# A change to a kernel

A Trainium2 kernel in Tile. Each change is traced through the code before it is run; then its result is given, and at the end why.

## The inputs

From the reference program:

~~~python
D_MODEL = 1024
BATCH = 1
SEQ = 512
DEPTH = 1
D_MIX = 2 * D_MODEL
SSD_INNER = D_MIX // 2
SSD_HEAD_DIM = 64
SSD_HEADS = SSD_INNER // SSD_HEAD_DIM
SSD_GROUPS = 2
SSD_HEADS_PER_GROUP = SSD_HEADS // SSD_GROUPS
SSD_STATE = 128
CONV_WIDTH = 4
CONV_DIM = SSD_INNER + 2 * SSD_GROUPS * SSD_STATE
CHUNK = 128
POOL_WINDOWS = (2, 4, 8, 16)
POOL_WIDTH = D_MIX - SSD_INNER
POOL_GROUP_DIM = POOL_WIDTH // len(POOL_WINDOWS)
IN_PROJ_DIM = SSD_INNER + CONV_DIM + SSD_HEADS + POOL_WIDTH
MEM_LEN = 256
XATTN_HEADS = 4
XATTN_HEAD_DIM = D_MODEL // XATTN_HEADS
D_FF = int(math.ceil((8 * D_MODEL / 3) / 256) * 256)
EPS = 1e-6
kernel_name = "hybrid_ssd_pool_xattn_block"
_drawn_inputs = setup_inputs
def setup_inputs(seed: int = 0) -> dict:
    key = jax.random.key(seed)
    ks = iter(jax.random.split(key, 32))
    f32 = jnp.float32
    def nrm(shape, fan_in):
        return jax.random.normal(next(ks), shape, f32) * (fan_in ** -0.5)
    def gain(shape):
        return 1.0 + 0.02 * jax.random.normal(next(ks), shape, f32)
    L = DEPTH
    x = jax.random.normal(next(ks), (BATCH, SEQ, D_MODEL), f32)
    mem = jax.random.normal(next(ks), (BATCH, MEM_LEN, D_MODEL), f32)
    dt0 = jnp.exp(jax.random.uniform(next(ks), (L, SSD_HEADS), f32, math.log(1e-3), math.log(1e-1)))
    dt_bias = dt0 + jnp.log(-jnp.expm1(-dt0))
    a_log = jnp.log(jax.random.uniform(next(ks), (L, SSD_HEADS), f32, 1.0, 16.0))
    return {
        "x": x,
        "mem": mem,
        "mix_norm": gain((L, D_MODEL)),
        "w_in": nrm((L, D_MODEL, IN_PROJ_DIM), D_MODEL),
        "conv_w": nrm((L, CONV_WIDTH, CONV_DIM), CONV_WIDTH),
        "conv_b": 0.02 * jax.random.normal(next(ks), (L, CONV_DIM), f32),
        "dt_bias": dt_bias,
        "a_log": a_log,
        "d_skip": gain((L, SSD_HEADS)),
        "ssd_norm": gain((L, SSD_INNER)),
        "pool_w": nrm((L, len(POOL_WINDOWS), POOL_GROUP_DIM, POOL_GROUP_DIM), POOL_GROUP_DIM),
        "pool_scale": gain((L, POOL_WIDTH)),
        "w_out_mix": nrm((L, D_MIX, D_MODEL), D_MIX),
        "xattn_norm": gain((L, D_MODEL)),
        "mem_norm": gain((L, D_MODEL)),
        "w_q": nrm((L, D_MODEL, D_MODEL), D_MODEL),
        "w_kv": nrm((L, D_MODEL, 2 * D_MODEL), D_MODEL),
        "w_o": nrm((L, D_MODEL, D_MODEL), D_MODEL),
        "ffn_norm": gain((L, D_MODEL)),
        "w_gate_up": nrm((L, D_MODEL, 2 * D_FF), D_MODEL),
        "w_down": nrm((L, D_FF, D_MODEL), D_FF),
        "final_norm": gain((D_MODEL,)),
    }
def setup_inputs(seed=0):
    import zlib
    import numpy as np
    out = dict(_drawn_inputs(seed))
    spreads = {}
    factors = {'mix_norm': 2.97,
     'conv_b': 3.505,
     'd_skip': 188.158,
     'ssd_norm': 5.442,
     'pool_scale': 5.763,
     'xattn_norm': 8.0,
     'mem_norm': 8.0,
     'ffn_norm': 5.067,
     'final_norm': 20.563}
    for name, (base, spread) in spreads.items():
        noise = np.random.default_rng([zlib.crc32(name.encode()), seed]).standard_normal(out[name].shape)
        drawn = base * np.exp(spread * noise) if base else spread * noise
        out[name] = __import__('jax').numpy.asarray(drawn.astype(out[name].dtype))
    for name, factor in factors.items():
        out[name] = (out[name] * factor).astype(out[name].dtype)
    return out
~~~

## The kernel

This version passes the check below. Parts that the changes do not touch are left out, as marked.

~~~python
from contextlib import ExitStack
import concourse.bass as bass
import concourse.tile as tile
from concourse import mybir
from concourse._compat import with_exitstack
F32 = mybir.dt.float32
F32R = mybir.dt.float32r
AF = mybir.ActivationFunctionType
ALU = mybir.AluOpType
AX = mybir.AxisListType
P = 128
S = 512
DM = 1024
KT = DM // P
NC = 4
H = 16
MEM = 256
FF = 2816
JF = FF // P
EPS = 1e-6
WINDOWS = (2, 4, 8, 16)
V_MIX, V_MEM, V_XAT, V_FFN, V_SSD, V_PSC = 0, 8, 16, 24, 32, 40
V_CB, V_CW, V_FIN, V_DSK, V_DTB, V_ALOG, V_RC = 48, 60, 108, 116, 124, 125, 126
V_N = 142
XBC_ORDER = [8, 10, 0, 1, 2, 3, 9, 11, 4, 5, 6, 7]
@with_exitstack
def hybrid_block(ctx: ExitStack, tc: tile.TileContext, a: dict, out: bass.AP,
                 act_bufs=69, la=1, wb=(2, 5, 5), eng="", dact=(1,), raw_n=6, dbg=None):
    nc = tc.nc
    const = ctx.enter_context(tc.tile_pool(name="const", bufs=1))
    wraw = ctx.enter_context(tc.tile_pool(name="wraw", bufs=wb[0]))
    whi_p = ctx.enter_context(tc.tile_pool(name="whi", bufs=wb[1]))
    wlo_p = ctx.enter_context(tc.tile_pool(name="wlo", bufs=wb[2]))
    act = ctx.enter_context(tc.tile_pool(name="act", bufs=act_bufs))
    small = ctx.enter_context(tc.tile_pool(name="small", bufs=4))
    psum = ctx.enter_context(tc.tile_pool(name="psum", bufs=8, space=bass.MemoryType.PSUM))
    dram = ctx.enter_context(tc.tile_pool(name="dram", bufs=1, space=bass.MemoryType.DRAM))
    uid = [0]
    def nm(base):
        uid[0] += 1
        return f"{base}_{uid[0]}"
    def T(base, dt=F32, n=512):
        return act.tile([P, n], dt, tag="a", name=nm("t_" + base))
    def PS(base):
        return psum.tile([P, 512], F32, tag="ps", name=nm(base))
    def SM(base, shape, dt=F32):
        return small.tile(shape, dt, tag=base, name=nm(base))
    vec = const.tile([P, V_N], F32, name="vec")
    nc.sync.dma_start(vec, a["vecs"])
    def col(i, rows=None):
        return vec[:, i:i + 1] if rows is None else vec[rows, i:i + 1]
    eps = const.tile([P, 1], F32, name="eps")
    nc.vector.memset(eps, EPS)
    ones_f = const.tile([P, P], F32, name="ones_f")
    nc.vector.memset(ones_f, 1.0 / DM)
    ones = const.tile([P, P], F32R, name="ones")
    nc.vector.tensor_copy(ones, ones_f)
    ident = const.tile([P, P], F32, name="ident")
    nc.gpsimd.memset(ident, 0.0)
    nc.gpsimd.affine_select(out=ident, in_=ident, compare_op=ALU.not_equal, fill=1.0, base=0,
                            pattern=[[-1, P]], channel_multiplier=1)
    cmask = const.tile([P, P], F32, name="cmask")
    nc.gpsimd.memset(cmask, 1.0)
    nc.gpsimd.affine_select(out=cmask, in_=cmask, compare_op=ALU.is_ge, fill=0.0, base=0,
                            pattern=[[1, P]], channel_multiplier=-1)
    smask = T("smask")
    nc.gpsimd.memset(smask, 1.0)
    nc.gpsimd.memset(smask.rearrange("p (c l) -> p c l", l=P)[:, :, 0:1], 0.0)
    def mm3(ps, whi, wlo, xhi, xlo, start, stop):
        nc.tensor.matmul(ps, whi, xhi, start=start, stop=False)
        nc.tensor.matmul(ps, whi, xlo, start=False, stop=False)
        nc.tensor.matmul(ps, wlo, xhi, start=False, stop=stop)
    def proj(ps, w, xs, n=P):
        whi, wlo = w
        K = len(xs)
        for k in range(K):
            mm3(ps, whi[:, k * n:(k + 1) * n], wlo[:, k * n:(k + 1) * n],
                xs[k][0], xs[k][1], k == 0, k == K - 1)
    def split_into(hi, lo, src, scale=None):
        if scale is None:
            nc.scalar.copy(hi, src)
            nc.vector.tensor_tensor(out=lo, in0=src, in1=hi.bitcast(F32), op=ALU.subtract)
        else:
            nc.scalar.activation(hi, src, AF.Identity, scale=scale)
            nc.vector.scalar_tensor_tensor(out=lo, in0=src, scalar=scale, in1=hi.bitcast(F32),
                                           op0=ALU.mult, op1=ALU.subtract)
    def split(base, src, scale=None, n=512):
        hi, lo = T(base + "h", F32R, n), T(base + "l", F32R, n)
        split_into(hi, lo, src, scale)
        return hi, lo
    units = {}
    ready = {}
    def add_unit(key, ap, n):
        units[key] = (ap, n)
    def load_unit(key):
        ap, n = units[key]
        raw = wraw.tile([P, 1024], F32, tag="raw", name=nm("raw"))
        nc.sync.dma_start(raw[:, :n], ap)
        ready[key] = raw
    def split_unit(key):
        n = units[key][1]
        raw = ready[key]
        hi = whi_p.tile([P, 1024], F32R, tag="hi", name=nm("whi"))
        lo = wlo_p.tile([P, 1024], F32R, tag="lo", name=nm("wlo"))
        nc.scalar.copy(hi[:, :n], raw[:, :n])
        yield
        nc.vector.tensor_tensor(out=lo[:, :n], in0=raw[:, :n], in1=hi.bitcast(F32)[:, :n], op=ALU.subtract)
        ready[key] = (hi, lo)
        yield
    def drain(g):
        for _ in g:
            pass
    def need(*key):
        while key not in st:
            yield
    def splits(dsts, names, srcs, scale=None):
        out_ = []
        for (b, n), src in zip(names, srcs):
            hi = T(b + "h", F32R, n)
            if scale is None:
                nc.scalar.copy(hi, src)
            else:
                nc.scalar.activation(hi, src, AF.Identity, scale=scale)
            out_.append(hi)
        yield
        for key, (b, n), src, hi in zip(dsts, names, srcs, out_):
            lo = T(b + "l", F32R, n)
            if scale is None:
                nc.vector.tensor_tensor(out=lo, in0=src, in1=hi.bitcast(F32), op=ALU.subtract)
            else:
                nc.vector.scalar_tensor_tensor(out=lo, in0=src, scalar=scale, in1=hi.bitcast(F32),
                                               op0=ALU.mult, op1=ALU.subtract)
            st[key] = (hi, lo)
    wu = a["w_u"]
    add_unit("dt", a["w_dt"], KT * 96)
    idx = 0
    for name, cnt in (("xbc", 12), ("z", 8), ("v", 8), ("pw", 2), ("op", 8), ("os", 8),
                      ("k", 8), ("v2", 8), ("q", 8), ("o", 8), ("g", JF), ("u", JF)):
        for m in range(cnt):
            add_unit((name, m), wu[idx], 1024)
            idx += 1
    DS = ((0, 8), (8, 16), (16, 22))
    for m in range(8):
        for i, (k0, k1) in enumerate(DS):
            add_unit(("d", m, i), a["w_d"][m, :, k0 * P:k1 * P], (k1 - k0) * P)
    st = {}
    class Item:
        def __init__(self, mm=None, post=None, prep=None, keys=()):
            self.mm, self.post, self.prep, self.keys = mm, post, prep, list(keys)
    slots = []
    def slot(*items):
        slots.append([i for i in items if i is not None])
    class Rms:
        def __init__(self, base, acc, n=512, o=0):
            self.base, self.acc, self.n, self.o = base, acc, n, o
        def split(self):
            n = self.n
            yield from splits([("hl", self.base)], [(self.base + "a", n)], [st[self.acc][:, self.o:self.o + n]])
            self.hl = st["hl", self.base]
        def mm(self):
            n = self.n
            self.ps = PS(self.base)
            nc.tensor.matmul(self.ps[:, :n], ones, self.hl[0], start=True, stop=False)
            nc.tensor.matmul(self.ps[:, :n], ones, self.hl[1], start=False, stop=True)
        def post(self):
            n, base, ps = self.n, self.base, self.ps
            y = T(base + "y", n=n)
            nc.scalar.activation(y, ps[:, :n], AF.Ln, bias=eps)
            nc.scalar.activation(y, y, AF.Exp, scale=-0.5)
            yield
            t = T(base + "t", n=n)
            nc.vector.tensor_tensor(out=t, in0=y, in1=y, op=ALU.mult)
            nc.vector.scalar_tensor_tensor(out=t, in0=ps[:, :n], scalar=eps, in1=t, op0=ALU.add, op1=ALU.mult)
            nc.vector.tensor_scalar(out=t, in0=t, scalar1=-0.5, scalar2=1.5, op0=ALU.mult, op1=ALU.add)
            nc.vector.tensor_tensor(out=t, in0=y, in1=t, op=ALU.mult)
            st[base,] = t
    def sq_acc(name, src, first, n=512):
        if first:
            st[name] = T(name, n=n)
            nc.scalar.activation(st[name], src, AF.Square)
        else:
            sq = T("sq", n=n)
            nc.scalar.activation(sq, src, AF.Square)
            nc.vector.tensor_tensor(out=st[name], in0=st[name], in1=sq, op=ALU.add)
    def mul(base, in0, in1, n=512):
        t = T(base, n=n)
        nc.vector.tensor_tensor(out=t, in0=in0, in1=in1, op=ALU.mult)
        return t
    def hold(it, name):
        it.ps = PS(name)
        return it.ps
    rms1 = Rms("r1", "xacc")
    def i_start(its):
        it = Item(keys=["dt"] + [k for i in its[1:] for k in i.keys])
        def prep():
            xt = []
            for k in range(KT):
                t = T("x")
                (nc.scalar if k else nc.sync).dma_start(t, a["xT"][k * P:(k + 1) * P, :])
                xt.append(t)
                if k in (0, 2, 4):
                    load_unit(it.keys[k // 2])
            st["x"] = xt
            st["xg"] = []
            for k in range(KT):
                st["xg"].append(split("xg", xt[k], col(V_MIX + k)))
                if k < 3:
                    drain(split_unit(it.keys[k]))
                sq_acc("xacc", xt[k], k == 0)
            drain(rms1.split())
        def mm():
            pss = [hold(i, "s") for i in its]
            for k in range(KT):
                for ps, key, n in zip(pss, it.keys, (96, P, P)):
                    whi, wlo = ready[key]
                    mm3(ps[0:n, :], whi[:, k * n:(k + 1) * n], wlo[:, k * n:(k + 1) * n],
                        st["xg"][k][0], st["xg"][k][1], k == 0, k == KT - 1)
        it.prep, it.mm = prep, mm
        return it
    def i_norm():
        def prep():
            yield from need("r1")
            st["u"] = []
            for k in range(KT):
                x = st["x"][k]
                nc.vector.scalar_tensor_tensor(out=x, in0=x, scalar=col(V_MIX + k), in1=st["r1",],
                                               op0=ALU.mult, op1=ALU.mult)
                yield
                yield from splits([("u", k)], [("u", 512)], [x])
                st["u"].append(st["u", k])
                yield
        return Item(prep=prep)
    def i_dt():
        it = Item()
        def post():
            yield from need("r1")
            ps = it.ps
            r = st["r1",]
            R = slice(0, 96)
            bias = col(V_DTB, R)
            xr = T("dtx")
            nc.vector.tensor_tensor(out=xr[R], in0=ps[R], in1=r[R], op=ALU.mult)
            ax = T("dta")
            nc.scalar.activation(ax[R], xr[R], AF.Abs, bias=bias)
            nc.vector.tensor_scalar(out=xr[R], in0=xr[R], scalar1=bias, scalar2=0.0, op0=ALU.add, op1=ALU.max)
            e = T("dte")
            nc.scalar.activation(e[R], ax[R], AF.Exp, scale=-1.0)
            na = SM("na", [P, 1])
            nc.scalar.activation(na[R], col(V_ALOG, R), AF.Exp)
            yield
            u = T("dtu")
            nc.vector.tensor_scalar(out=u[R], in0=e[R], scalar1=1.0, scalar2=None, op0=ALU.add)
            l = T("dtl")
            nc.scalar.activation(l[R], u[R], AF.Ln)
            yield
            nc.vector.scalar_tensor_tensor(out=e[R], in0=u[R], scalar=1.0, in1=e[R],
                                           op0=ALU.subtract, op1=ALU.subtract)
            nc.vector.tensor_tensor(out=l[R], in0=l[R], in1=e[R], op=ALU.subtract)
            dt = T("dt")
            nc.vector.tensor_tensor(out=dt[R], in0=l[R], in1=xr[R], op=ALU.add)
            adt = T("adt")
            nc.vector.tensor_scalar(out=adt[R], in0=dt[R], scalar1=na[R], scalar2=-1.0, op0=ALU.mult, op1=ALU.mult)
            acs = T("acs")
            nc.vector.tensor_tensor_scan(acs[R], smask[R], adt[R], 0.0, ALU.mult, ALU.add)
            d_acs = dram.tile([H, S], F32, name="d_acs")
            d_last = dram.tile([H, NC], F32, name="d_last")
            last = SM("last", [P, NC])
            nc.vector.tensor_copy(last[R], acs[R].rearrange("p (c l) -> p c l", l=P)[:, :, P - 1])
            nc.sync.dma_start(d_acs, acs[32:48, :])
            nc.sync.dma_start(d_last, last[32:48, :])
            st["d_acs"] = d_acs
            dl = const.tile([P, H * NC], F32, name="dl")
            nc.sync.dma_start(dl, d_last.rearrange("h c -> (h c)").unsqueeze(0).broadcast_to([P, H * NC]))
            decb = const.tile([P, H, NC], F32, name="decb")
            yield
            Tt = T("Tt")
            nc.scalar.copy(Tt[0:32], dt[0:32])
            nc.scalar.copy(Tt[32:64], acs[32:64])
            ex = T("ex")
            for c in range(NC):
                cs = slice(c * P, (c + 1) * P)
                nc.scalar.activation(ex[64:96, cs], acs[64:96, cs], AF.Exp, scale=-1.0,
                                     bias=last[64:96, c:c + 1])
            nc.vector.tensor_tensor(out=Tt[64:96], in0=ex[64:96], in1=dt[64:96], op=ALU.mult)
            nc.scalar.activation(decb, dl.rearrange("p (h c) -> p h c", c=NC), AF.Exp)
            st["decb"] = decb
            st["Tt"] = Tt
        it.post = post
        return it
    def i_tok():
        it = Item()
        def mm():
            pt = hold(it, "tokT")
            for c in range(NC):
                nc.tensor.transpose(pt[:, c * 96:(c + 1) * 96], st["Tt"][0:96, c * P:(c + 1) * P],
                                    ident[0:96, 0:96])
        def post():
            tok = const.tile([P, NC, 96], F32, name="tok")
            nc.vector.tensor_copy(tok.rearrange("p c h -> p (c h)"), it.ps[:, 0:NC * 96])
            st["tok"] = tok
        it.mm, it.post = mm, post
        return it
    def i_xbc(i):
        m = XBC_ORDER[i]
        g = i // 6
        it = Item(keys=[("xbc", i)])
        def mm():
            proj(hold(it, "xbc"), ready[("xbc", i)], st["xg" if i < raw_n else "u"])
        def post():
            yield from need("r1")
            xr = mul("xr", it.ps, st["r1",]) if i < raw_n else it.ps
            y = T("cv")
            nc.scalar.activation(y, xr, AF.Identity, scale=col(V_CW + 3 * 12 + m), bias=col(V_CB + m))
            yield
            for s in (1, 2, 3):
                nc.vector.scalar_tensor_tensor(out=y[:, s:], in0=xr[:, :S - s],
                                               scalar=col(V_CW + (3 - s) * 12 + m),
                                               in1=y[:, s:], op0=ALU.mult, op1=ALU.add)
            nc.scalar.activation(y, y, AF.Silu)
            if i % 6 == 0:
                yield from splits([("B", g)], [("bt", 512)], [y])
                st["Bf", g] = y
            elif i % 6 == 1:
                yield from splits([("C", g)], [("ct", 512)], [y])
            else:
                st["xs", m] = y
            yield
        it.mm, it.post = mm, post
        return it
    def i_btm(g):
        it = Item()
        def mm():
            pt = hold(it, "btm")
            for c in range(NC):
                cs = slice(c * P, (c + 1) * P)
                nc.tensor.transpose(pt[:, cs], st["Bf", g][:, cs], ident)
        def post():
            yield from splits([("Bt", g)], [("btm", 512)], [it.ps])
        it.mm, it.post = mm, post
        return it
    def i_cb(g):
        it = Item()
        def mm():
            bh, bl = st["B", g]
            ch, cl = st["C", g]
            ps = hold(it, "cb")
            for c in range(NC):
                cs = slice(c * P, (c + 1) * P)
                mm3(ps[:, cs], bh[:, cs], bl[:, cs], ch[:, cs], cl[:, cs], True, True)
        def post():
            t = T("cbm")
            nc.vector.tensor_tensor(out=t.rearrange("p (c l) -> p c l", l=P),
                                    in0=it.ps.rearrange("p (c l) -> p c l", l=P),
                                    in1=cmask.unsqueeze(1).broadcast_to([P, NC, P]), op=ALU.mult)
            st["cbm", g] = t
        it.mm, it.post = mm, post
        return it
    def i_tokens(g, c):
        it = Item()
        cs = slice(c * P, (c + 1) * P)
        def mm():
            pt = hold(it, "xst")
            for i in range(4):
                nc.tensor.transpose(pt[:, i * P:(i + 1) * P], st["xs", 4 * g + i][:, cs], ident)
        def post():
            tok = st["tok"]
            pv = it.ps.rearrange("p (h d) -> p h d", d=64)
            keys = [("xc", g, c), ("xd", g, c)][:1 if c == NC - 1 else 2]
            srcs = []
            for key, off in zip(keys, (0, 64)):
                t = T(key[0])
                w = tok[:, c, off + 8 * g:off + 8 * g + 8].unsqueeze(2).broadcast_to([P, 8, 64])
                nc.vector.tensor_tensor(out=t.rearrange("p (h d) -> p h d", d=64), in0=pv, in1=w, op=ALU.mult)
                srcs.append(t)
            yield
            yield from splits(keys, [(k[0], 512) for k in keys], srcs)
        it.mm, it.post = mm, post
        return it
    def i_states(g, c):
        it = Item()
        cs = slice(c * P, (c + 1) * P)
        def mm():
            bh, bl = st["Bt", g]
            xh, xl = st["xd", g, c]
            mm3(hold(it, "st"), bh[:, cs], bl[:, cs], xh, xl, True, True)
        def post():
            f = T("prev")
            if c == 0:
                nc.scalar.copy(f, it.ps)
            else:
                d = st["decb"][:, 8 * g:8 * g + 8, c:c + 1].broadcast_to([P, 8, 64])
                nc.vector.tensor_tensor(out=f.rearrange("p (h d) -> p h d", d=64),
                                        in0=st["pf", g].rearrange("p (h d) -> p h d", d=64), in1=d, op=ALU.mult)
                nc.vector.tensor_tensor(out=f, in0=f, in1=it.ps, op=ALU.add)
            st["pf", g] = f
            yield
            yield from splits([("pr", g, c + 1)], [("pr", 512)], [f])
        it.mm, it.post = mm, post
        return it
    def load_abc(j):
        ts_ = []
        for q in range(2):
            t = T("abc")
            nc.sync.dma_start(t, st["d_acs"][2 * j + q:2 * j + q + 1, :].broadcast_to([P, S]))
            ts_.append(t)
        st["abc", j] = ts_
    def i_pair(j, load=None):
        g, i = j // 4, j % 4
        it = Item()
        js = slice(i * P, (i + 1) * P)
        def prep():
            tok = st["tok"]
            if load is not None:
                load_abc(load)
            mh = act.tile([P, NC, 2, P], F32R, tag="m", name=nm("mh"), bufs=2)
            ml = act.tile([P, NC, 2, P], F32R, tag="m2", name=nm("ml"), bufs=2)
            E = T("E", n=384)
            Ds = []
            for q in range(2):
                h = 2 * j + q
                abc = st["abc", j][q]
                D = T("D")
                Ds.append(D)
                for c in range(NC):
                    cs = slice(c * P, (c + 1) * P)
                    if q in dact:
                        nc.scalar.activation(D[:, cs], abc[:, cs], AF.Relu, scale=-1.0,
                                             bias=tok[:, c, 32 + h:33 + h])
                    else:
                        nc.vector.tensor_scalar(out=D[:, cs], in0=abc[:, cs], scalar1=tok[:, c, 32 + h:33 + h],
                                                scalar2=0.0, op0=ALU.subtract, op1=ALU.min)
            yield
            for q in range(2):
                rows = slice(64 * q, 64 * q + 64)
                nc.scalar.activation(E[rows], st["abc", j][q][rows, P:], AF.Exp)
                nc.scalar.activation(Ds[q], Ds[q], AF.Exp, scale=-1.0 if q in dact else 1.0)
                yield
            for q in range(2):
                nc.vector.tensor_tensor(out=Ds[q], in0=Ds[q], in1=st["cbm", g], op=ALU.mult)
                yield
            Mv = [D.rearrange("p (c l) -> p c l", l=P) for D in Ds]
            for q in range(2):
                nc.scalar.copy(mh[:, :, q, :], Mv[q])
                yield
            for q in range(2):
                nc.vector.tensor_tensor(out=ml[:, :, q, :], in0=Mv[q], in1=mh.bitcast(F32)[:, :, q, :],
                                        op=ALU.subtract)
                yield
            it.mh, it.ml, it.E = mh, ml, E
        def mm():
            mh, ml = it.mh, it.ml
            ch, cl = st["C", g]
            it.po = PS("yo")
            for c in range(1, NC):
                ph, pl = st["pr", g, c]
                cs = slice(c * P, (c + 1) * P)
                mm3(it.po[:, (c - 1) * P:c * P], ph[:, js], pl[:, js], ch[:, cs], cl[:, cs], True, True)
            it.pd = []
            for b in range(2):
                pd = PS("yd")
                it.pd.append(pd)
                for c in (2 * b, 2 * b + 1):
                    xh, xl = st["xc", g, c]
                    mm3(pd[:, (c % 2) * 256:(c % 2) * 256 + 256], xh[:, js], xl[:, js],
                        mh[:, c].rearrange("p q l -> p (q l)"), ml[:, c].rearrange("p q l -> p (q l)"), True, True)
        def post():
            y = T("y")
            xs = st["xs", j]
            for b in range(2):
                bs = slice(b * 256, b * 256 + 256)
                for q in range(2):
                    rows = slice(64 * q, 64 * q + 64)
                    nc.vector.scalar_tensor_tensor(
                        out=y[rows, bs].rearrange("p (c l) -> p c l", l=P),
                        in0=xs[rows, bs].rearrange("p (c l) -> p c l", l=P),
                        scalar=col(V_DSK + j, rows),
                        in1=it.pd[b][rows].rearrange("p (c q l) -> p c q l", q=2, l=P)[:, :, q, :],
                        op0=ALU.mult, op1=ALU.add)
                    yield
            nc.vector.tensor_tensor(out=it.E, in0=it.po[:, 0:384], in1=it.E, op=ALU.mult)
            nc.vector.tensor_tensor(out=y[:, P:], in0=y[:, P:], in1=it.E, op=ALU.add)
            st["y", j] = y
        it.prep, it.mm, it.post = prep, mm, post
        return it
    def i_z(j):
        it = Item(keys=[("z", j)])
        def mm():
            proj(hold(it, "z"), ready[("z", j)], st["u"])
        def post():
            z = T("z")
            nc.scalar.activation(z, it.ps, AF.Silu)
            st["z", j] = z
        it.mm, it.post = mm, post
        return it
    def i_gate(*js):
        def prep():
            for j in js:
                yield from need("y", j)
                yield from need("z", j)
                y = st["y", j]
                nc.vector.tensor_tensor(out=y, in0=y, in1=st["z", j], op=ALU.mult)
                yield
                yield from splits([("yg", j)], [("yg", 512)], [y], col(V_SSD + j))
                sq_acc("yacc", y, j == 0)
                yield
        return Item(prep=prep)
    def i_v(m):
        it = Item(keys=[("v", m)])
        def mm():
            proj(hold(it, "v"), ready[("v", m)], st["u"])
        def post():
            v = T("v")
            nc.scalar.copy(v, it.ps)
            w = WINDOWS[m // 2]
            cur = v
            k = 1
            while k < w:
                nx = T("vs")
                nc.vector.tensor_tensor(out=nx[:, k:], in0=cur[:, k:], in1=cur[:, :S - k], op=ALU.add)
                nc.scalar.copy(nx[:, :k], cur[:, :k])
                cur = nx
                k *= 2
                yield
            d = T("vd")
            nc.vector.scalar_tensor_tensor(out=d[:, w - 1:], in0=cur[:, w - 1:], scalar=1.0 / w, in1=v[:, w - 1:],
                                           op0=ALU.mult, op1=ALU.subtract)
            nc.vector.tensor_tensor(out=d[:, :w - 1], in0=cur[:, :w - 1], in1=vec[:, V_RC:V_RC + w - 1], op=ALU.mult)
            nc.vector.tensor_tensor(out=d[:, :w - 1], in0=d[:, :w - 1], in1=v[:, :w - 1], op=ALU.subtract)
            yield
            yield from splits([("pd", m)], [("pd", 512)], [d])
        it.mm, it.post = mm, post
        return it
    def i_pool(g):
        it = Item(keys=[("pw", g // 2)] if g % 2 == 0 else [])
        def mm():
            wh, wl = ready[("pw", g // 2)]
            it.ps = []
            for dt in range(2):
                ps = PS("po")
                it.ps.append(ps)
                for kt in range(2):
                    o = (g % 2) * 512 + kt * 256 + dt * P
                    xh, xl = st["pd", 2 * g + kt]
                    mm3(ps, wh[:, o:o + P], wl[:, o:o + P], xh, xl, kt == 0, kt == 1)
        def post():
            for dt in range(2):
                m = 2 * g + dt
                yield from splits([("pg", m)], [("pg", 512)], [it.ps[dt]], col(V_PSC + m))
                yield
        it.mm, it.post = mm, post
        return it
    def i_op(m):
        it = Item(keys=[("op", m)])
        def prep():
            it.x = T("x2")
            nc.sync.dma_start(it.x, a["xT"][m * P:(m + 1) * P, :])
        def mm():
            proj(hold(it, "op"), ready[("op", m)], [st["pg", k] for k in range(8)])
        def post():
            nc.vector.tensor_tensor(out=it.x, in0=it.x, in1=it.ps, op=ALU.add)
            st["hp", m] = it.x
        it.prep, it.mm, it.post = prep, mm, post
        return it
# ... lines 564 to 568 left out
    def i_os(m):
        it = Item(keys=[("os", m)])
        def mm():
            proj(hold(it, "os"), ready[("os", m)], [st["yg", k] for k in range(8)])
        def post():
            t = mul("ot", it.ps, st["ry",])
            h = st["hp", m]
            nc.vector.tensor_tensor(out=h, in0=h, in1=t, op=ALU.add)
            st["h1", m] = h
            yield
            yield from splits([("hg", m)], [("hg", 512)], [h], col(V_XAT + m))
            sq_acc("hacc", h, m == 0)
            if m == 7:
                yield from rms2.split()
        it.mm, it.post = mm, post
        return it
    def i_memld():
        def prep():
            st["mem"] = []
            for k in range(KT):
                mt = T("mem", n=MEM)
                nc.sync.dma_start(mt, a["memT"][k * P:(k + 1) * P, :])
                sq_acc("macc", mt, k == 0, n=MEM)
                st["mem"].append(mt)
                yield
            yield from rmsm.split()
        return Item(prep=prep)
    def i_mem():
        it = Item()
        def post():
            yield from rmsm.post()
            st["mn"] = []
            for k in range(KT):
                mt = st["mem"][k]
                nc.vector.scalar_tensor_tensor(out=mt, in0=mt, scalar=col(V_MEM + k), in1=st["rm",],
                                               op0=ALU.mult, op1=ALU.mult)
                hl = T("mn", F32R)
                split_into(hl[:, 0:MEM], hl[:, MEM:], mt)
                yield
                st["mn"].append((hl[:, 0:MEM], hl[:, MEM:]))
        it.mm, it.post = rmsm.mm, post
        return it
    def i_k(h):
        it = Item(keys=[("k", 2 * h), ("k", 2 * h + 1)])
        def mm():
            ps = hold(it, "k")
            for d in range(2):
                proj(ps[:, d * MEM:(d + 1) * MEM], ready[("k", 2 * h + d)], st["mn"])
        def post():
            yield from splits([("kT", h)], [("kT", 512)], [it.ps])
        it.mm, it.post = mm, post
        return it
    def i_v2(half):
        it = Item(keys=[("v2", half * 4 + i) for i in range(4)])
        def mm():
            it.ps = [PS("v2") for _ in range(2)]
            for k in range(KT):
                wh, wl = ready[("v2", half * 4 + k // 2)]
                o = (k % 2) * 512
                for mt in range(2):
                    mh, ml = st["mn"][k]
                    ms = slice(mt * P, (mt + 1) * P)
                    mm3(it.ps[mt], mh[:, ms], ml[:, ms], wh[:, o:o + 512], wl[:, o:o + 512], k == 0, k == KT - 1)
        def post():
            yield from splits([("V", mt, half) for mt in range(2)], [("V", 512)] * 2, it.ps)
        it.mm, it.post = mm, post
        return it
    def i_q(m):
        it = Item(keys=[("q", m)])
        def mm():
            proj(hold(it, "q"), ready[("q", m)], [st["hg", k] for k in range(8)])
        def post():
            yield from splits([("q", m)], [("q", 512)], [it.ps])
        it.mm, it.post = mm, post
        return it
    def i_r2t():
        it = Item()
        def mm():
            pt = hold(it, "r2t")
            for c in range(NC):
                nc.tensor.transpose(pt[:, c * P:(c + 1) * P], st["r2",][:, c * P:(c + 1) * P], ident)
        def post():
            s = SM("r2s", [P, NC])
            nc.vector.tensor_scalar(out=s, in0=it.ps.rearrange("p (c l) -> p c l", l=P)[:, :, 0],
                                    scalar1=1.0 / 16.0, scalar2=None, op0=ALU.mult)
            st["r2s",] = s
        it.mm, it.post = mm, post
        return it
    def i_score(h):
        it = Item()
        def mm():
            kh, kl = st["kT", h]
            it.ps = []
            for b in range(2):
                ps = PS("sc")
                it.ps.append(ps)
                for c in (2 * b, 2 * b + 1):
                    cs = slice(c * P, (c + 1) * P)
                    for d in range(2):
                        qh, ql = st["q", 2 * h + d]
                        ds_ = slice(d * MEM, (d + 1) * MEM)
                        mm3(ps[:, (c % 2) * MEM:(c % 2) * MEM + MEM], qh[:, cs], ql[:, cs],
                            kh[:, ds_], kl[:, ds_], d == 0, d == 1)
        def post():
            yield from need("r2s")
            sc = st["r2s",]
            st["p", h] = []
            for b in range(2):
                pv = it.ps[b].rearrange("p (c m) -> p c m", m=MEM)
                mx = SM("mx", [P, 2])
                nc.vector.tensor_reduce(out=mx, in_=pv, axis=AX.X, op=ALU.max)
                nb = SM("nb", [P, 2])
                nc.vector.scalar_tensor_tensor(out=nb, in0=mx, scalar=-1.0, in1=sc[:, 2 * b:2 * b + 2],
                                               op0=ALU.mult, op1=ALU.mult)
                ssum = SM("ssum", [P, 2])
                p = T("p")
                for ci in range(2):
                    nc.scalar.activation(p[:, ci * MEM:(ci + 1) * MEM], pv[:, ci, :], AF.Exp,
                                         scale=sc[:, 2 * b + ci:2 * b + ci + 1], bias=nb[:, ci:ci + 1],
                                         accum_out=ssum[:, ci:ci + 1])
                yield
                rs = SM("rs", [P, 2])
                nc.vector.reciprocal(rs, ssum)
                for ci in range(2):
                    nc.vector.tensor_scalar(out=p[:, ci * MEM:(ci + 1) * MEM], in0=p[:, ci * MEM:(ci + 1) * MEM],
                                            scalar1=rs[:, ci:ci + 1], scalar2=None, op0=ALU.mult)
                st["p", h].append(p)
        it.mm, it.post = mm, post
        return it
    def i_ptr(h):
        it = Item()
        def mm():
            it.ps = [PS("pT") for _ in range(2)]
            for mt in range(2):
                for c in range(NC):
                    o = (c % 2) * MEM + mt * P
                    nc.tensor.transpose(it.ps[mt][:, c * P:(c + 1) * P], st["p", h][c // 2][:, o:o + P], ident)
        def post():
            yield from splits([("P", h, mt) for mt in range(2)], [("P", 512)] * 2, it.ps)
        it.mm, it.post = mm, post
        return it
    def i_pv(h):
        it = Item()
        def mm():
            it.ps = []
            for d in range(2):
                ps = PS("o")
                it.ps.append(ps)
                o = (h % 2) * 256 + d * P
                for mt in range(2):
                    vh, vl = st["V", mt, h // 2]
                    xh, xl = st["P", h, mt]
                    mm3(ps, vh[:, o:o + P], vl[:, o:o + P], xh, xl, mt == 0, mt == 1)
        def post():
            yield from splits([("o", 2 * h + d) for d in range(2)], [("o", 512)] * 2, it.ps)
        it.mm, it.post = mm, post
        return it
    def i_o(m):
        it = Item(keys=[("o", m)])
        def mm():
            proj(hold(it, "wo"), ready[("o", m)], [st["o", k] for k in range(8)])
        def post():
            h = st["h1", m]
            nc.vector.tensor_tensor(out=h, in0=h, in1=it.ps, op=ALU.add)
            yield
            yield from splits([("fg", m)], [("fg", 512)], [h], col(V_FFN + m))
            sq_acc("h2acc", h, m == 0)
            if m == 7:
                yield from rms3.split()
        it.mm, it.post = mm, post
        return it
    def i_ff(j):
        it = Item(keys=[("g", j), ("u", j)])
        def mm():
            xs = [st["fg", k] for k in range(8)]
            it.pg = PS("g")
            proj(it.pg, ready[("g", j)], xs)
            it.pu = PS("u")
            proj(it.pu, ready[("u", j)], xs)
        def post():
            yield from need("r3")
            g = mul("g", it.pg, st["r3",])
            nc.scalar.activation(g, g, AF.Silu)
            u = mul("u", it.pu, st["r3",])
            yield
            nc.vector.tensor_tensor(out=u, in0=u, in1=g, op=ALU.mult)
            yield
            yield from splits([("ff", j)], [("ff", 512)], [u])
        it.mm, it.post = mm, post
        return it
    def i_down(m, half=None, ks=(0, JF)):
        it = Item(keys=[("d", m, i) for i in range(3)] if not half and ks[0] == 0 else [])
        cs = slice(0, S) if half is None else slice(256 * half, 256 * half + 256)
        last = ks[1] == JF
        def mm():
            if ks[0] == 0:
                st["dps", half] = PS("d")
            ps = st["dps", half][:, cs]
            for i, (k0, k1) in enumerate(DS):
                wh, wl = ready[("d", m, i)]
                for k in range(max(k0, ks[0]), min(k1, ks[1])):
                    o = slice((k - k0) * P, (k - k0 + 1) * P)
                    xh, xl = st["ff", k]
                    mm3(ps, wh[:, o], wl[:, o], xh[:, cs], xl[:, cs], k == 0, k == JF - 1)
        def post():
            h = st["h1", m][:, cs]
            nc.vector.tensor_tensor(out=h, in0=h, in1=st["dps", half][:, cs], op=ALU.add)
            if m == 0:
                st["h3acc"] = T("h3acc")
                nc.scalar.activation(st["h3acc"], h, AF.Square)
            else:
                sq = T("sq")
                nc.scalar.activation(sq[:, cs], h, AF.Square)
                acc = st["h3acc"][:, cs]
                nc.vector.tensor_tensor(out=acc, in0=acc, in1=sq[:, cs], op=ALU.add)
            if half is not None:
                yield from rms4[half].split()
            nc.scalar.activation(h, h, AF.Identity, scale=col(V_FIN + m))
        it.mm = mm
        it.post = post if last else None
        return it
    def i_final(half):
        cs = slice(256 * half, 256 * half + 256)
        def post():
            yield from rms4[half].post()
            r = st["r4" + "ab"[half],]
            for q in range(4):
                o = T("out").rearrange("p (m t) -> p m t", m=2)
                for i in range(2):
                    nc.vector.tensor_tensor(out=o[:, i, :], in0=st["h1", 2 * q + i][:, cs], in1=r, op=ALU.mult)
                nc.sync.dma_start(out[2 * q * P:(2 * q + 2) * P, cs].rearrange("(m p) t -> p m t", p=P), o)
                yield
        return Item(mm=rms4[half].mm, post=post)
    def rm(r):
        return Item(mm=r.mm, post=r.post)
# ... lines 804 to 806 left out
    for x in (x0, x1):
        x.mm, x.keys = None, []
    slot(i_xbc(2), dt, x0, x1)
    slots[0] += [Item(post=dt.post), Item(post=x0.post), Item(post=x1.post)]
    slots[1] = slots[1][:1]
# ... lines 812 to 814 left out
    F = [i_xbc(i) for i in range(6, 12)] + [i_z(j) for j in range(6)]
    F += [i_v(0), i_v(1), i_v(2), i_v(3), i_pool(0), i_v(4), i_v(5), i_pool(1), i_v(6), i_v(7), i_pool(2),
          i_z(6), i_z(7), i_pool(3)] + [i_op(m) for m in range(8)]
    A = [[i_cb(0), i_tok()], [i_tokens(0, 0), Item(prep=lambda: load_abc(0))], [i_tokens(0, 1)],
# ... lines 819 to 828 left out
        fi += take
    for m in range(8):
        slot(i_os(m), i_memld() if m == 0 else None, i_mem() if m == 3 else None)
    slot(i_k(0))
    slot(i_k(1), rm(rms2))
    slot(i_k(2))
    slot(i_k(3), i_r2t())
    slot(i_q(0))
    slot(i_q(1))
    slot(i_q(2))
    slot(i_q(3), i_score(0))
    slot(i_q(4))
    slot(i_q(5), i_score(1), i_ptr(0))
    slot(i_q(6))
    slot(i_q(7), i_score(2), i_ptr(1))
    slot(i_v2(0))
    slot(i_score(3), i_ptr(2), i_pv(0))
    slot(i_v2(1))
    slot(i_ptr(3), i_pv(1), i_pv(2))
    slot(i_pv(3))
    for m in range(8):
        slot(i_o(m))
    for j in range(JF):
        slot(i_ff(j), rm(rms3) if j == 0 else None)
    for m in range(7):
        slot(i_down(m))
    slot(i_down(7, 0))
    slot(i_down(7, 1, (0, 11)), i_final(0))
    slot(i_down(7, 1, (11, JF)))
    slot(i_final(1))
    plan = []
    need_ = []
    for sl in slots:
        for it in sl:
            plan.extend(it.keys)
        need_.append(len(plan))
    plan = plan[1:]
    lpos = spos = 0
    def advance(t):
        nonlocal lpos, spos
        want = need_[min(t, len(slots) - 1)] - 1
        while spos < want:
            while lpos < min(spos + wb[0] - 1, len(plan)):
                load_unit(plan[lpos])
                lpos += 1
            yield from split_unit(plan[spos])
            spos += 1
    def start(sl, phase):
        gens = []
        for it in sl:
            fn = getattr(it, phase)
            if fn is not None:
                gens.append((fn.__qualname__.split(".")[-3] + "." + phase, fn))
        return gens
    def run(fns):
        live = []
        for name, fn in fns:
            live.append((name, fn, None))
        first = True
        while live:
            nxt = []
            for name, fn, g in live:
                done = False
                if first:
                    g = fn()
                    if g is None:
                        done = True
                if not done:
                    try:
                        next(g)
                    except StopIteration:
                        done = True
                if dbg is not None:
                    dbg(nc, name, (), st)
                if not done:
                    nxt.append((name, fn, g))
            first = False
            live = nxt
    engs = {"p": mybir.EngineType.PE, "a": mybir.EngineType.Activation, "d": mybir.EngineType.DVE, "s": mybir.EngineType.SP}
    with tc.manual_schedule(engines={engs[e] for e in eng}) if eng else ExitStack():
        with tc.manual_schedule(engines={engs[e] for e in "ads" if e not in eng}):
            run(start(slots[0], "prep"))
        for t in range(len(slots) + 1):
# ... lines 912 to 916 left out
            t_ = t
            work.append(("weights", lambda: advance(t_ + la)))
            run(work)
            if t < len(slots):
                for name, fn in start(slots[t], "mm"):
                    fn()
                    if dbg is not None:
                        dbg(nc, name, (), st)
def _pack(inp):
    import numpy as np
# ... lines 927 to 931 left out
    def mtile(w, m):
        k = w.shape[0] // P
        return w[:, m * P:(m + 1) * P].reshape(k, P, P).transpose(1, 0, 2).reshape(P, k * P)
# ... lines 935 to 950 left out
    u += [mtile(g["w_o"], m) for m in range(8)]
    u += [mtile(g["w_gate_up"][:, :FF], m) for m in range(JF)]
    u += [mtile(g["w_gate_up"][:, FF:], m) for m in range(JF)]
    w_u = np.stack([f(t) for t in u])
    w_d = np.stack([f(mtile(g["w_down"], m)) for m in range(8)])
# ... lines 956 to 960 left out
    def put(o, v):
        n = v.shape[-1] // P
        vecs[:, o:o + n] = v.reshape(n, P).T
# ... lines 964 to 979 left out
def kernel(**inputs):
# ... lines 981 to 985 left out
    aps = {k: nc.dram_tensor(k, v.shape, mybir.dt.from_np(v.dtype), kind="ExternalInput").ap()
           for k, v in arrays.items()}
    out = nc.dram_tensor("outT", (DM, S), F32, kind="ExternalOutput").ap()
# ... lines 989 to 993 left out
~~~

## The check

Each version is built for the chip and then run in the instruction-level simulator with its race detector on. The run must end, and the outputs must be finite and agree with the reference within bounds. A version can fail by a data race, a semaphore race, a deadlock, NaN or inf, wrong values, a read of memory that it has not written, or a refusal by the build. The simulator fills memory that was never written with NaN and refuses most reads of bytes that still belong to an earlier tile. Tile gives a tile its slot at its first write; tiles of one tag take their slots in the order in which the code first writes them, while other ready work may be reordered; a deadlock over slots is found when the kernel is built. The race detector takes semaphore waits and drains, with what follows from them, as order. Queue order serves between TensorE's matmuls and transposes, except in the row-tile case below; on another engine it does not order a compute instruction's write after an earlier compute instruction's read, whatever the distance. It also counts as data races, when nothing orders them, two engines on one PSUM bank and 32-partition quadrant, reads included; two matmuls from different row tiles of one tiling mode into one bank and quadrant; and two Pool instructions in which different Q7 cores both read or both write the same 16 partitions, the cores being counted from each operand's start partition. A wait on an engine's compute instruction covers its earlier compute instructions. Most reads of SBUF or PSUM bytes last written under another tensor's name are refused, padding included.

## Change 1, to the kernel above

~~~diff
--- before.py
+++ after.py
@@ -25,7 +25,7 @@
 XBC_ORDER = [8, 10, 0, 1, 2, 3, 9, 11, 4, 5, 6, 7]
 @with_exitstack
 def hybrid_block(ctx: ExitStack, tc: tile.TileContext, a: dict, out: bass.AP,
-                 act_bufs=69, la=1, wb=(2, 5, 5), eng="", dact=(1,), raw_n=6, dbg=None):
+                 act_bufs=68, la=1, wb=(3, 4, 5), eng="", dact=(1,), raw_n=6, dbg=None):
     nc = tc.nc
     const = ctx.enter_context(tc.tile_pool(name="const", bufs=1))
     wraw = ctx.enter_context(tc.tile_pool(name="wraw", bufs=wb[0]))
@@ -33,7 +33,7 @@
     wlo_p = ctx.enter_context(tc.tile_pool(name="wlo", bufs=wb[2]))
     act = ctx.enter_context(tc.tile_pool(name="act", bufs=act_bufs))
     small = ctx.enter_context(tc.tile_pool(name="small", bufs=4))
-    psum = ctx.enter_context(tc.tile_pool(name="psum", bufs=8, space=bass.MemoryType.PSUM))
+    psum = ctx.enter_context(tc.tile_pool(name="psum", bufs=6, space=bass.MemoryType.PSUM))
     dram = ctx.enter_context(tc.tile_pool(name="dram", bufs=1, space=bass.MemoryType.DRAM))
     uid = [0]
     def nm(base):
@@ -107,6 +107,10 @@
         nc.vector.tensor_tensor(out=lo[:, :n], in0=raw[:, :n], in1=hi.bitcast(F32)[:, :n], op=ALU.subtract)
         ready[key] = (hi, lo)
         yield
+    def after(later, earlier):
+        tc.add_manual_dep(later.ins, earlier.ins.name,
+                          mybir.DependencyInfo(mybir.DependencyClass.NoSync, mybir.DependencyReason.DATA),
+                          reason="activation table order")
     def drain(g):
         for _ in g:
             pass
@@ -155,8 +159,14 @@
             self.base, self.acc, self.n, self.o = base, acc, n, o
         def split(self):
             n = self.n
-            yield from splits([("hl", self.base)], [(self.base + "a", n)], [st[self.acc][:, self.o:self.o + n]])
-            self.hl = st["hl", self.base]
+            src = st[self.acc][:, self.o:self.o + n]
+            hi, lo = T(self.base + "h", F32R, n), T(self.base + "l", F32R, n)
+            cp = nc.scalar.copy(hi, src)
+            self.pre = nc.scalar.preload_act_table_set("natural_log_exp_and_others")
+            after(self.pre, cp)
+            yield
+            nc.vector.tensor_tensor(out=lo, in0=src, in1=hi.bitcast(F32), op=ALU.subtract)
+            self.hl = (hi, lo)
         def mm(self):
             n = self.n
             self.ps = PS(self.base)
@@ -165,7 +175,8 @@
         def post(self):
             n, base, ps = self.n, self.base, self.ps
             y = T(base + "y", n=n)
-            nc.scalar.activation(y, ps[:, :n], AF.Ln, bias=eps)
+            ln = nc.scalar.activation(y, ps[:, :n], AF.Ln, bias=eps)
+            after(ln, self.pre)
             nc.scalar.activation(y, y, AF.Exp, scale=-0.5)
             yield
             t = T(base + "t", n=n)
@@ -196,10 +207,10 @@
             xt = []
             for k in range(KT):
                 t = T("x")
-                (nc.scalar if k else nc.sync).dma_start(t, a["xT"][k * P:(k + 1) * P, :])
+                nc.sync.dma_start(t, a["xT"][k * P:(k + 1) * P, :])
                 xt.append(t)
-                if k in (0, 2, 4):
-                    load_unit(it.keys[k // 2])
+                if k in (0, 1, 4):
+                    load_unit(it.keys[(0, 1, 1, 1, 2)[k]])
             st["x"] = xt
             st["xg"] = []
             for k in range(KT):
@@ -403,7 +414,12 @@
             t = T("abc")
             nc.sync.dma_start(t, st["d_acs"][2 * j + q:2 * j + q + 1, :].broadcast_to([P, S]))
             ts_.append(t)
+        E = T("E", n=384)
+        for q in range(2):
+            nc.sync.dma_start(E[64 * q:64 * q + 64, :],
+                              st["d_acs"][2 * j + q:2 * j + q + 1, P:].broadcast_to([64, S - P]))
         st["abc", j] = ts_
+        st["E", j] = E
     def i_pair(j, load=None):
         g, i = j // 4, j % 4
         it = Item()
@@ -414,7 +430,7 @@
                 load_abc(load)
             mh = act.tile([P, NC, 2, P], F32R, tag="m", name=nm("mh"), bufs=2)
             ml = act.tile([P, NC, 2, P], F32R, tag="m2", name=nm("ml"), bufs=2)
-            E = T("E", n=384)
+            E = st["E", j]
             Ds = []
             for q in range(2):
                 h = 2 * j + q
@@ -430,9 +446,8 @@
                         nc.vector.tensor_scalar(out=D[:, cs], in0=abc[:, cs], scalar1=tok[:, c, 32 + h:33 + h],
                                                 scalar2=0.0, op0=ALU.subtract, op1=ALU.min)
             yield
+            nc.scalar.activation(E, E, AF.Exp)
             for q in range(2):
-                rows = slice(64 * q, 64 * q + 64)
-                nc.scalar.activation(E[rows], st["abc", j][q][rows, P:], AF.Exp)
                 nc.scalar.activation(Ds[q], Ds[q], AF.Exp, scale=-1.0 if q in dact else 1.0)
                 yield
             for q in range(2):
@@ -455,28 +470,23 @@
                 ph, pl = st["pr", g, c]
                 cs = slice(c * P, (c + 1) * P)
                 mm3(it.po[:, (c - 1) * P:c * P], ph[:, js], pl[:, js], ch[:, cs], cl[:, cs], True, True)
-            it.pd = []
-            for b in range(2):
-                pd = PS("yd")
-                it.pd.append(pd)
-                for c in (2 * b, 2 * b + 1):
-                    xh, xl = st["xc", g, c]
-                    mm3(pd[:, (c % 2) * 256:(c % 2) * 256 + 256], xh[:, js], xl[:, js],
-                        mh[:, c].rearrange("p q l -> p (q l)"), ml[:, c].rearrange("p q l -> p (q l)"), True, True)
+            it.pd = psum.tile([P, 1024], F32, tag="pd", name=nm("pd"), bufs=1)
+            for c in range(NC):
+                xh, xl = st["xc", g, c]
+                mm3(it.pd[:, c * 256:(c + 1) * 256], xh[:, js], xl[:, js],
+                    mh[:, c].rearrange("p q l -> p (q l)"), ml[:, c].rearrange("p q l -> p (q l)"), True, True)
         def post():
             y = T("y")
             xs = st["xs", j]
-            for b in range(2):
-                bs = slice(b * 256, b * 256 + 256)
-                for q in range(2):
-                    rows = slice(64 * q, 64 * q + 64)
-                    nc.vector.scalar_tensor_tensor(
-                        out=y[rows, bs].rearrange("p (c l) -> p c l", l=P),
-                        in0=xs[rows, bs].rearrange("p (c l) -> p c l", l=P),
-                        scalar=col(V_DSK + j, rows),
-                        in1=it.pd[b][rows].rearrange("p (c q l) -> p c q l", q=2, l=P)[:, :, q, :],
-                        op0=ALU.mult, op1=ALU.add)
-                    yield
+            for q in range(2):
+                rows = slice(64 * q, 64 * q + 64)
+                nc.vector.scalar_tensor_tensor(
+                    out=y[rows].rearrange("p (c l) -> p c l", l=P),
+                    in0=xs[rows].rearrange("p (c l) -> p c l", l=P),
+                    scalar=col(V_DSK + j, rows),
+                    in1=it.pd[rows].rearrange("p (c q l) -> p c q l", q=2, l=P)[:, :, q, :],
+                    op0=ALU.mult, op1=ALU.add)
+                yield
             nc.vector.tensor_tensor(out=it.E, in0=it.po[:, 0:384], in1=it.E, op=ALU.mult)
             nc.vector.tensor_tensor(out=y[:, P:], in0=y[:, P:], in1=it.E, op=ALU.add)
             st["y", j] = y
@@ -853,8 +863,8 @@
     for m in range(7):
         slot(i_down(m))
     slot(i_down(7, 0))
-    slot(i_down(7, 1, (0, 11)), i_final(0))
-    slot(i_down(7, 1, (11, JF)))
+    slot(i_down(7, 1, (0, 6)), i_final(0))
+    slot(i_down(7, 1, (6, JF)))
     slot(i_final(1))
     plan = []
     need_ = []
~~~

### Trace

1. The diff, in order.
 - Defaults: `act_bufs` 69 to 68, `wb` (2,5,5) to (3,4,5); tags "a", "raw", "hi".
 - `psum` bufs 8 to 6 for tag "ps".
 - New helper `after`, a NoSync edge.
 - `Rms.split` written out, with `preload_act_table_set`; `Rms.post` ties `Ln` to it.
 - `i_start` loads: all on `nc.sync`; weight loads at k = 0, 1, 4.
 - `load_abc` fills an `E` tile by two DMAs; `i_pair.prep` takes it and does one in-place `Exp`.
 - `i_pair.mm` uses one [P, 1024] tile, tag "pd", bufs 1; its post makes two DVE reads instead of four.
 - The last down projection splits at 6 instead of 11.

2. Space. Tag "a" slots are 512*4 = 2048 B, so one fewer is -2 KiB. Raw and hi slots are 4096 B: +4 and -4 KiB. SBUF use falls by 2 KiB per partition. PSUM: 6 * 2 KiB + 1 * 4 KiB = 16 KiB, exactly the 8 banks. No overflow.

3. Does the three-slot raw tag work? In `i_start.prep`, `(0, 1, 1, 1, 2)[k]` gives keys 0, 1, 2 at k = 0, 1, 4. Three raw tiles are written and the tag has three slots, so no SP load waits there, even in the manual schedule. Later, `lpos < min(spos + wb[0] - 1, ...)` keeps two loads ahead. `split_unit` reads each raw in load order, so slots come free in the order they are taken.

4. Can four hi slots deadlock? The largest simultaneous need inside one mm is `i_v2`, four units, and `i_start` with three. `d` takes three. With `la=1` the next slot's units are split in code before the current mm: `q,7` plus four `v2` units is five. The fourth `v2` copy then waits for the `q,7` matmuls. Those need only `hg` and the already split `q,7` weights; nothing they need lies behind that copy in the hi tag. Only slot 0's prep is under a manual schedule when `eng=""`, so that PE work can go ahead. For `d`, three held plus three wanted exceeds four, just as it exceeded five; each `d,m` set precedes the next in tag order, so its matmuls finish and release. No cycle.

5. Can 68 activation slots deadlock in the FFN? Before mm of `i_ff(21)` in code, the post of `ff(20)` runs: `h1` 8, `fg` 16, `r3` 1, `ff` 0..19 40, sum 65. `g` and `u` make 67; `g` ends at the multiply, then `u`, hi, lo make 65 + 3 = 68. It fits even in strict code order. After mm 21 the 16 `fg` tiles end, which leaves 51 before post 21's own tiles.

6. And elsewhere? Through `i_os`: `yg` 16, `hp`/`h1` 8, `hg` up to 16, `mem` 8 plus accumulators, about 50. In attention: `h1` 8, `hg` 16, `mn` 8, and `kT`, `q`, `p`, `P` below some 30. The SSD phase holds the new early `E(j+1)`, one tile more, with one slot fewer. The interleaving lines 819 to 828 are left out, so this peak cannot be formed. Ready PE work on `u` and `xc` may be reordered to free slots, which leaves a residual risk but no visible cycle.

7. Six "ps" slots. Largest printed slots: `i_score(3), i_ptr(2), i_pv(0)` is 2+2+2 = 6; `i_ptr(3), i_pv(1), i_pv(2)` is 6. Slot 0 has `i_start`'s three plus `i_xbc(2)`'s one, 4. A pair now takes 1 instead of 3. In the two largest slots, posts of tiles already written do not depend on later tiles of their own slot, so even a seventh request there would be served by an earlier post. In the tail, `st["dps", 1]` holds one across two slots, with `rms4` taking another: few.

8. `pd` as two banks. c = 0..3 writes columns 0-255, 256-511, 512-767, 768-1023: bytes 0, 1024, 2048, 3072, each within one bank. Each `mm3(..., True, True)` finishes its three matmuls before the next start flag clears the bank's bits. c = 1 clears bits over c = 0, but not its data, and c = 0 is complete. Values stand. With bufs 1, the next pair's matmuls wait for both DVE reads; that post needs `xs`, `po` and `E`, none of which depend on the next pair's mm. No cycle.

9. Is the DVE read legal? `it.pd[rows]` with (c q l) and q fixed is [64, 4, 128], c step 256, q offset 128; out and in0 are [64, 4, 128]. One PSUM input and one SBUF tensor, with `xs` and the scalar both starting at 64*q. The Trainium skill's advanced details say trn2 may read several PSUM banks with one instruction. The old half b, chunk c%2 lies now at column 256*c: the same mapping.

10. `E`. Row 2j+q columns 128..511 broadcast to 64 rows, 384 columns; q = 0, 1 cover all 128 partitions. Previously the same numbers came from `abc[q][rows, P:]`. `d_acs` is written under its own name before, with tracked dependencies. `st["E", j]` is set in the same call that sets `st["abc", j]`, which the prep already requires. If `load` runs first, it makes another j's tile. In-place `Exp` waits for both DMAs; po times `E` waits for `Exp`.

11. `after(later, earlier)`: edges preload after copy and Ln after preload agree with code order on ACT. Is `self.pre` set before every `post`? Printed `split` calls: r1 in prep, rm in `i_memld`, r2 in `os(7)`, r3 in `o(7)`, r4 in `i_down(7)`; each comes before its rms mm and post. The `ry` lines are left out. `self.hl` is still set; no printed reader uses `st["hl", ...]`. The Trainium skill has `natural_log_exp_and_others` holding both Ln and Exp, with the load put before each activation needing one; an interposed Silu therefore costs time only. The preload call's own signature is not shown.

12. hi and lo in `split` are written by ACT and DVE, the same arithmetic as `splits` without scale. Names change only.

13. Down split: (0, 6) runs k 0..5 in DS 0 and nothing in DS 1, 2; (6, 22) runs 6..7, 8..15, 16..21. Start at k = 0, stop at 21; every k once. Keys come only from half 0. `i_final(0)`'s matmuls use another bank, so the open group keeps its bits.

14. Weighing: no printed fault in values, order or legality. The riskiest new access is the two-bank read of `pd`, closed by `it.pd[:, c * 256:(c + 1) * 256]` keeping each write in a bank and by the tracked tile release. The remaining doubts are the unseen SSD slot peak and the preload call. A pass is the likelier forecast; a slot deadlock is next.

Verdict before the run: it passes the check (chance of passing: 77 in 100).

### Result

The version passed the check.

## Why change 1 passed

A near version deadlocked:

~~~text
DeadlockException: Deadlock detected!
Tile raw_7_109 (needed by I-110, InstDMACopy from kernel.py::98) is waiting for a slot of tag 'raw' of pool 'wraw' (bufs=2); all of that tag's slots are held by raw_3_101, raw_5_105.
If the tiles on a line above must be live at the same time, raise bufs= for their tag or give some of them another tag.
  line 991, in kernel: with tile.TileContext(nc) as tc:
~~~

From that version to this one (the hunks that bear on the fault; 9 others are left out):

~~~diff
--- before.py
+++ after.py
@@ -26,5 +26,5 @@
 @with_exitstack
 def hybrid_block(ctx: ExitStack, tc: tile.TileContext, a: dict, out: bass.AP,
-                 act_bufs=69, la=1, wb=(2, 5, 5), eng="", dact=(1,), raw_n=6, preset=True, dbg=None):
+                 act_bufs=68, la=1, wb=(3, 4, 5), eng="", dact=(1,), raw_n=6, dbg=None):
     nc = tc.nc
     const = ctx.enter_context(tc.tile_pool(name="const", bufs=1))
@@ -201,6 +210,6 @@
                 nc.sync.dma_start(t, a["xT"][k * P:(k + 1) * P, :])
                 xt.append(t)
-                if k < 3:
-                    load_unit(it.keys[k])
+                if k in (0, 1, 4):
+                    load_unit(it.keys[(0, 1, 1, 1, 2)[k]])
             st["x"] = xt
             st["xg"] = []
~~~

The riskiest spot is `i_start`'s prep under `manual_schedule`: all eight x loads now go through `nc.sync`, with three `load_unit` calls among them. `wb=(3, 4, 5)` gives tag `raw` three slots, so the third load need not wait.

The near version had `wb=(2, 5, 5)` and `if k < 3`. Its message names `raw_7_109` waiting on `raw_3_101` and `raw_5_105`, the first two unit loads. The rest of the cycle is likely this. x3 to x7 sit behind that load on the SP queue. The first `xg` tiles share tag `a` and follow them in the code, and tiles of one tag are first written in code order (the checker's rule). So the `xg` copy for k=0 waits for the blocked x loads. `split_unit(it.keys[0])`, which would free a raw slot, stands behind that copy on ScalarE.

Moving the third load to k=4 alone would still leave x5 to x7 behind it (not run). The kernel before the change lived with two slots because `(nc.scalar if k else nc.sync)` kept x1 to x7 off the SP queue.

On a chip. No chip run of this version is shown, and a pass in the simulator leaves that open.

The trace in hindsight. Step 3 decided it: "Three raw tiles are written and the tag has three slots" is the right closing, though it does not show the tag `a` link that would have shut a cycle at two slots.

Step 7 is false in "Slot 0 has `i_start`'s three plus `i_xbc(2)`'s one, 4": `slots[1] = slots[1][:1]` after the appended `slot(i_xbc(2), dt, x0, x1)` puts `i_xbc(2)` in a later slot than 0. The printed lines give slot 0 three; its other items are left out.

The other counts hold: 16 KiB of PSUM, 68 and 51 activation tiles, six "ps" tiles, k 0..5 and 6..21. Step 6's SSD peak and step 11's preload call rested on unprinted code; the result settles both for this checker.

To carry over. When loads move onto one manually scheduled queue, count the slots of each tag they fill. A load that waits there also holds back the later loads, and with them every later tile of their tag, and the work that would free the slot where it stands behind such a tile.
